# A change to a kernel

A Trainium2 kernel in Tile. Each change is traced through the code before it is run; then its result is given, and at the end why.

## The inputs

From the reference program:

~~~python
D_MODEL = 1024
BATCH = 1
SEQ = 512
DEPTH = 2
N_MEM = 256
RMS_EPS = 1e-6
N_SUBNORMS = 6
ML_HEADS = 4
ML_QK_DIM = D_MODEL // 2 // ML_HEADS
ML_V_DIM = D_MODEL // ML_HEADS
ML_CHUNK = 64
ML_GATE_CAP = 15.0
ML_IN_WIDTH = 2 * ML_HEADS * ML_QK_DIM + 2 * D_MODEL + 2 * ML_HEADS
SB_HEADS = 16
SB_HEAD_DIM = D_MODEL // SB_HEADS
SB_BLOCK = 128
XA_HEADS = 4
XA_HEAD_DIM = D_MODEL // XA_HEADS
D_FF = -(-8 * D_MODEL // (3 * 256)) * 256
N_ML_LAYERS = (DEPTH + 1) // 2
N_SB_LAYERS = DEPTH // 2
kernel_name = "hybrid_mlstm_stickbreak_memxattn_trunk"
_drawn_inputs = setup_inputs
def setup_inputs(seed: int = 0) -> dict:
    key = jax.random.key(seed)
    ks = jax.random.split(key, 16)
    def w(k, shape, fan_in):
        return jax.random.normal(k, shape, jnp.float32) * (fan_in ** -0.5)
    x = jax.random.normal(ks[0], (BATCH, SEQ, D_MODEL), jnp.float32)
    mem = jax.random.normal(ks[1], (BATCH, N_MEM, D_MODEL), jnp.float32)
    mem_norm_gain = 1.0 + 0.02 * jax.random.normal(ks[2], (D_MODEL,), jnp.float32)
    norm_gains = 1.0 + 0.02 * jax.random.normal(ks[3], (DEPTH, N_SUBNORMS, D_MODEL), jnp.float32)
    ml_w_in = w(ks[4], (N_ML_LAYERS, D_MODEL, ML_IN_WIDTH), D_MODEL)
    kb1, kb2 = jax.random.split(ks[5])
    b_in = 0.01 * jax.random.normal(kb1, (N_ML_LAYERS, ML_HEADS), jnp.float32)
    b_f = jnp.linspace(3.0, 6.0, ML_HEADS)[None, :] + 0.01 * jax.random.normal(kb2, (N_ML_LAYERS, ML_HEADS), jnp.float32)
    ml_b_gate = jnp.concatenate([b_in, b_f], axis=-1)
    ml_head_gain = 1.0 + 0.02 * jax.random.normal(ks[6], (N_ML_LAYERS, D_MODEL), jnp.float32)
    ml_w_out = w(ks[7], (N_ML_LAYERS, D_MODEL, D_MODEL), D_MODEL)
    sb_w_qkv = w(ks[8], (N_SB_LAYERS, D_MODEL, 3 * D_MODEL), D_MODEL)
    sb_w_out = w(ks[9], (N_SB_LAYERS, D_MODEL, D_MODEL), D_MODEL)
    xa_w_q = w(ks[10], (DEPTH, D_MODEL, D_MODEL), D_MODEL)
    xa_w_kv = w(ks[11], (DEPTH, D_MODEL, 2 * D_MODEL), D_MODEL)
    xa_w_o = w(ks[12], (DEPTH, D_MODEL, D_MODEL), D_MODEL)
    ffn_w_gate_up = w(ks[13], (DEPTH, D_MODEL, 2 * D_FF), D_MODEL)
    ffn_w_down = w(ks[14], (DEPTH, D_FF, D_MODEL), D_FF)
    return {"x": x, "mem": mem, "mem_norm_gain": mem_norm_gain, "norm_gains": norm_gains,
            "ml_w_in": ml_w_in, "ml_b_gate": ml_b_gate, "ml_head_gain": ml_head_gain, "ml_w_out": ml_w_out,
            "sb_w_qkv": sb_w_qkv, "sb_w_out": sb_w_out,
            "xa_w_q": xa_w_q, "xa_w_kv": xa_w_kv, "xa_w_o": xa_w_o,
            "ffn_w_gate_up": ffn_w_gate_up, "ffn_w_down": ffn_w_down}
def setup_inputs(seed=0):
    import zlib
    import numpy as np
    out = dict(_drawn_inputs(seed))
    spreads = {}
    factors = {}
    for name, (base, spread) in spreads.items():
        noise = np.random.default_rng([zlib.crc32(name.encode()), seed]).standard_normal(out[name].shape)
        drawn = base * np.exp(spread * noise) if base else spread * noise
        out[name] = __import__('jax').numpy.asarray(drawn.astype(out[name].dtype))
    for name, factor in factors.items():
        out[name] = (out[name] * factor).astype(out[name].dtype)
    return out
~~~

## The kernel

This version passes the check below. Lines that stand in the diff are not repeated here, as marked.

~~~python
import numpy as np
import concourse.bass as bass
import concourse.mybir as mybir
F32 = mybir.dt.float32
R = mybir.dt.float32r
BF16 = mybir.dt.bfloat16
I32 = mybir.dt.int32
AF = mybir.ActivationFunctionType
ALU = mybir.AluOpType
AX = mybir.AxisListType
PSUM = bass.MemoryType.PSUM
DRAM = bass.MemoryType.DRAM
P = 128
D = 1024
S = 512
NT = S // P
KD = D // P
NMEM = 256
EPS = 1e-6
MLH, MLK, MLV = 4, 128, 256
SBH, SBD = 16, 64
XAH, XAD = 4, 256
DFF = 2816
NF = DFF // P
GROUPS = ((0, 12), (12, 22))
BIG = 1e30
class Pair:
    def __init__(self, hi, lo):
        self.hi, self.lo = hi, lo
    def __getitem__(self, i):
        return Pair(self.hi[i], self.lo[i])
class Trunk:
    def __init__(self, tc, pools):
        self.tc, self.nc = tc, tc.nc
        self.pools = pools
        self.count = 0
    def tile(self, pool, shape, dt=F32, tag=None, **kw):
        self.count += 1
        return self.pools[pool].tile(list(shape), dt, tag=tag or pool, name=f"{tag or pool}_{self.count}", **kw)
    def big(self, *shape, dt=F32):
        return self.tile("s4", (P,) + shape, dt)
    def half(self, *shape, dt=F32):
# ... lines 43 to 52 stand in the diff
            nc.scalar.copy(pair.hi, src)
            nc.vector.tensor_tensor(out=pair.lo, in0=src, in1=pair.hi.bitcast(F32), op=ALU.subtract)
        else:
            nc.scalar.activation(pair.hi, src, AF.Copy, scale=scale)
            nc.vector.scalar_tensor_tensor(
                out=pair.lo, in0=src, scalar=scale, in1=pair.hi.bitcast(F32), op0=ALU.mult, op1=ALU.subtract
            )
    def mm3(self, out, a, b, start, stop, **kw):
        nc = self.nc
        nc.tensor.matmul(out, lhsT=a.lo, rhs=b.hi, start=start, stop=False, **kw)
        nc.tensor.matmul(out, lhsT=a.hi, rhs=b.lo, start=False, stop=False, **kw)
        nc.tensor.matmul(out, lhsT=a.hi, rhs=b.hi, start=False, stop=stop, **kw)
    def weight(self, src, shape):
        raw = self.tile("wr", (P,) + shape)
        self.last_load = self.nc.sync.dma_start(raw, src)
        w = Pair(self.tile("wh", (P,) + shape, R), self.tile("wl", (P,) + shape, R))
        self.split(w, raw)
        return w
    def w_fm(self, w, c):
        return self.weight(w[:, c : c + P].rearrange("(k p) c -> p k c", p=P), (KD, P))
    def w_tm(self, w, k, c):
        return self.weight(w[k * P : (k + 2) * P, c : c + 512].rearrange("(k p) c -> p k c", p=P), (2, 512))
    def proj_fm(self, out, w, h, n0, n1):
        for k in range(KD):
            self.mm3(out, w[:, k], h(k)[:, n0:n1], k == 0, k == KD - 1)
    def proj_tm(self, h, ntok, w, c0, nhalf, evac, ktiles=KD):
        for n in range(nhalf):
            ws = [self.w_tm(w, 2 * u, c0 + n * 512) for u in range(ktiles // 2)]
            for t in range(ntok):
                ps = self.acc()
                for k in range(ktiles):
                    self.mm3(ps, h(k)[:, t * P : (t + 1) * P], ws[k // 2][:, k % 2], k == 0, k == ktiles - 1)
                evac(n, t, ps)
    def rsqrt(self, y, v, n=1):
        nc = self.nc
        vh = self.small(n, tag=f"vh{n}")
        bits = self.small(n, I32, tag=f"vb{n}")
        nc.vector.tensor_scalar(out=vh, in0=v, scalar1=-0.5, scalar2=None, op0=ALU.mult)
        nc.vector.tensor_scalar(out=bits, in0=v.bitcast(I32), scalar1=1, scalar2=None, op0=ALU.logical_shift_right)
        nc.vector.tensor_scalar(
            out=y.bitcast(I32), in0=bits, scalar1=-1.0, scalar2=float(0x5F3759DF), op0=ALU.mult, op1=ALU.add
        )
        u = self.small(n, tag=f"vu{n}")
        for _ in range(3):
            if n == 1:
                nc.vector.tensor_scalar(out=u, in0=y, scalar1=y, scalar2=vh, op0=ALU.mult, op1=ALU.mult)
            else:
                nc.vector.tensor_tensor(out=u, in0=y, in1=y, op=ALU.mult)
                nc.vector.tensor_tensor(out=u, in0=u, in1=vh, op=ALU.mult)
            nc.vector.scalar_tensor_tensor(out=y, in0=u, scalar=1.5, in1=y, op0=ALU.add, op1=ALU.mult)
# ... lines 103 to 122 stand in the diff
        hi = [self.big(per, n, dt=R) for _ in range(KD // per)]
        lo = [self.big(per, n, dt=R) for _ in range(KD // per)]
        def at(k):
            return Pair(hi[k // per][:, k % per], lo[k // per][:, k % per])
        at.groups = [(g * per, Pair(hi[g], lo[g])) for g in range(KD // per)]
        at.per = per
        return at
# ... lines 130 to 136 stand in the diff
            per = min(dst.per, 4)
            for k in range(0, 4, per):
                k0, pair = dst.groups[(4 * b + k) // dst.per]
                o = 4 * b + k - k0
# ... lines 141 to 147 stand in the diff
                yg[t] = ys[t] if ys else self.big(D)
                ss[t] = self.small(2, tag="ss2")
            if ys:
                nc.vector.tensor_tensor(out=yg[t][:, sl], in0=ps, in1=ys[t][:, sl], op=ALU.add)
                self.sumsq(yg[t][:, sl], ss[t][:, n : n + 1])
                nc.vector.tensor_tensor(out=yg[t][:, sl], in0=yg[t][:, sl], in1=g_post[:, sl], op=ALU.mult)
            else:
# ... lines 155 to 164 stand in the diff
                nc.scalar.dma_start(out[t * P : (t + 1) * P], x)
                return
            if spill is not None:
                nc.scalar.dma_start(spill[t], x)
            self.prenorm(yg[t], x, g_pre)
            self.transpose_into(dst, t, yg[t])
        return evac
    def constants(self):
        nc = self.nc
        c = self.pools["c"]
        def diag(dt, name):
            m = c.tile([P, P], dt, name=name)
            nc.gpsimd.memset(m, 0.0)
            nc.gpsimd.affine_select(
                out=m, in_=m, compare_op=ALU.not_equal, fill=1.0, base=0, pattern=[[-1, P]], channel_multiplier=1
            )
            return m
        self.ident = diag(F32, "ident")
        self.ident_b = diag(BF16, "ident_b")
        self.above = c.tile([P, P], BF16, name="above")
        nc.gpsimd.memset(self.above, 0.0)
        nc.gpsimd.affine_select(
            out=self.above, in_=self.above, compare_op=ALU.is_ge, fill=BIG, base=0, pattern=[[1, P]], channel_multiplier=-1
        )
        self.strict = c.tile([P, P], BF16, name="strict")
        nc.gpsimd.memset(self.strict, 0.0)
        nc.gpsimd.affine_select(
            out=self.strict, in_=self.strict, compare_op=ALU.is_gt, fill=-BIG, base=0, pattern=[[1, P]], channel_multiplier=-1
        )
        tri = c.tile([P, P], F32, name="tri0")
        nc.gpsimd.memset(tri, -1.0)
        nc.gpsimd.affine_select(
            out=tri, in_=tri, compare_op=ALU.is_ge, fill=0.0, base=0, pattern=[[-1, P]], channel_multiplier=1
        )
        self.tri = c.tile([P, P], R, name="trir")
        nc.scalar.copy(self.tri, tri)
        ones = c.tile([P, P], F32, tag="tri0", name="tri1")
# ... lines 202 to 212 stand in the diff
        nc.gpsimd.memset(wg.hi.bitcast(F32), 0.0)
        nc.gpsimd.memset(wg.lo.bitcast(F32), 0.0)
        self.split(wg[:, :, 0:4], graw[:, :, 0:4])
        self.split(wg[:, :, 32:36], graw[:, :, 4:8])
        bias = self.small(1, tag="gbias")
        nc.gpsimd.memset(bias, 0.0)
# ... lines 219 to 231 stand in the diff
        mloc = self.half(S)
        ones = self.half(P)
        nc.gpsimd.memset(ones[0:4], 1.0)
        lap = self.big(6, P)
        mp = None
        for c in range(NT):
            sl = slice(c * P, (c + 1) * P)
            nc.vector.tensor_tensor_scan(nb[:, sl], ones[0:4], sp[0:4, sl], 0.0, ALU.mult, ALU.add)
        nc.vector.scalar_tensor_tensor(out=la, in0=th[0:4], scalar=15.0, in1=nb, op0=ALU.mult, op1=ALU.add)
        for c in range(NT):
            sl = slice(c * P, (c + 1) * P)
            init = 0.0 if mp is None else mp[0:4]
            nc.vector.tensor_tensor_scan(mloc[0:4, sl], la[:, sl], la[:, sl], init, ALU.max, ALU.max)
            if c < NT - 1:
                e = (c + 1) * P - 1
                mp = self.small(1, tag="mp")
                nc.vector.tensor_tensor(out=mp[0:4], in0=mloc[0:4, e : e + 1], in1=nb[:, e : e + 1], op=ALU.subtract)
        at = {}
        n = 0
        for i in range(1, NT):
            e = i * P - 1
            for j in range(i):
                dst = lap[0:4, n]
                src = at[(i - 1, j)] if j < i - 1 else la[:, j * P : (j + 1) * P]
                nc.vector.tensor_scalar(out=dst, in0=src, scalar1=nb[:, e : e + 1], scalar2=None, op0=ALU.subtract)
                at[(i, j)] = dst
                n += 1
        fl = self.half(S)
        nc.vector.tensor_tensor(out=fl[0:4], in0=nb, in1=mloc[0:4], op=ALU.subtract)
# ... lines 261 to 267 stand in the diff
        for n, ij in enumerate(order):
            nc.tensor.transpose(colps[:, 4 * n : 4 * n + 4], at[ij], self.ident[0:4, 0:4])
            col[ij] = cols[:, 4 * n : 4 * n + 4]
        floor = []
        for i in range(NT):
            n = 10 + i
            nc.tensor.transpose(colps[:, 4 * n : 4 * n + 4], fl[0:4, i * P : (i + 1) * P], self.ident[0:4, 0:4])
            floor.append(cols[:, 4 * n : 4 * n + 4])
        nc.vector.tensor_copy(cols, colps[:, 0:56])
        mrow = self.big(2, S)
        msel = self.big(2, S)
        for t_ in (mrow, msel):
            nc.gpsimd.memset(t_[0:4], 0.0)
        msel4 = [(mrow, 0), (mrow, 1), (msel, 0), (msel, 1)]
        for hh in range(MLH):
            t_, o = msel4[hh]
            nc.gpsimd.tensor_copy(t_[0:4, o], mloc[0:4])
            nc.gpsimd.affine_select(
                out=t_[0:4, o], in_=t_[0:4, o], compare_op=ALU.is_equal, fill=0.0, base=-hh, pattern=[[0, S]], channel_multiplier=1
            )
        v = []
        for t in range(NT):
            vt = Pair(self.big(MLH, 258, dt=R), self.big(MLH, 258, dt=R))
            nc.gpsimd.memset(vt.hi[:, :, 256:257].bitcast(F32), 1.0)
            nc.gpsimd.memset(vt.hi[:, :, 257:258].bitcast(F32), 0.0)
            nc.gpsimd.memset(vt.lo[:, :, 256:258].bitcast(F32), 0.0)
            v.append(vt)
        def evac_v(n, t, ps):
            self.split(v[t][:, 2 * n : 2 * n + 2, 0:256], ps.rearrange("p (a c) -> p a c", c=256))
        self.proj_tm(h, NT, w_in, 2 * QK, 2, evac_v)
        sd = {}
        odd = None
        for hh in range(MLH):
            qk = []
            for c in (0, QK):
                w = self.w_fm(w_in, c + hh * MLK)
                ps = self.acc()
                self.proj_fm(ps, w, h, 0, S)
                tl = self.big(2, S, dt=R)
                pr = Pair(tl[:, 0], tl[:, 1])
                self.split(pr, ps)
# ... lines 309 to 315 stand in the diff
                nc.tensor.matmul(md[:, c * P : (c + 1) * P], lhsT=self.ident_b, rhs=self.above, start=False, stop=c == NT - 1)
            main = Pair(self.big(1024, dt=R), self.big(1024, dt=R))
            if hh % 2 == 0:
                odd = self.big(4, 256, dt=R)
            sd[hh, 0], sd[hh, 3], sd[hh, 1] = main[:, 0:512], main[:, 512:640], main[:, 640:1024]
            o = 2 * (hh % 2)
            sd[hh, 2] = Pair(odd[:, o], odd[:, o + 1])
            for j in range(NT):
                wd = (NT - j) * P
                dec = self.half(S)
                for i in range(j, NT):
                    src = (md if i == j else mb)[:, i * P : (i + 1) * P]
# ... lines 328 to 334 stand in the diff
                )
# ... lines 336 to 352 stand in the diff
                nc.vector.scalar_tensor_tensor(
                    out=dh, in0=ps[:, 256:257], scalar=-1.0, in1=floor[t][:, hh : hh + 1], op0=ALU.mult, op1=ALU.max
                )
                nc.vector.tensor_tensor(out=dh, in0=ps[:, 256:257], in1=dh, op=ALU.max)
                self.sumsq(ps[:, 0:256], ss[:, hh : hh + 1])
                nums.append(ps)
            rinv, vv, y = self.small(4, tag="rinv"), self.small(4, tag="vv"), self.small(4, tag="y4")
            nc.vector.reciprocal(out=rinv, in_=den)
            nc.vector.tensor_tensor(out=vv, in0=ss, in1=rinv, op=ALU.mult)
            nc.vector.tensor_tensor(out=vv, in0=vv, in1=rinv, op=ALU.mult)
            nc.vector.tensor_scalar(out=vv, in0=vv, scalar1=1.0 / MLV, scalar2=EPS, op0=ALU.mult, op1=ALU.add)
            self.rsqrt(y, vv, 4)
            nc.vector.tensor_tensor(out=y, in0=y, in1=rinv, op=ALU.mult)
            o = self.big(D)
            for hh in range(MLH):
                sl = slice(hh * MLV, (hh + 1) * MLV)
                nc.vector.scalar_tensor_tensor(
# ... lines 370 to 436 stand in the diff
        g = self.gain(gain_row)
        dst = self.acts(NMEM)
        for t in range(NMEM // P):
# ... lines 440 to 457 stand in the diff
        v = [Pair(self.big(D, dt=R), self.big(D, dt=R)) for _ in range(NMEM // P)]
        def evac_v(n, t, ps):
            self.split(v[t][:, n * 512 : (n + 1) * 512], ps)
        self.proj_tm(m, NMEM // P, w_kv, D, 2, evac_v)
        return kt, v
    def cross(self, h, kv, w_q, w_o, finish):
        nc = self.nc
        kt, v = kv
        ot = []
        for hh in range(XAH):
            q = Pair(self.big(2, S, dt=R), self.big(2, S, dt=R))
            for c in range(2):
                ps = self.acc()
                self.proj_fm(ps, self.w_fm(w_q, hh * XAD + c * P), h, 0, S)
                self.split(q[:, c], ps)
            pr = self.big(NT, NMEM)
# ... lines 474 to 480 stand in the diff
                nc.vector.tensor_scalar(
                    out=mx[:, t : t + 1], in0=mx[:, t : t + 1], scalar1=-scale, scalar2=None, op0=ALU.mult
                )
                nc.scalar.activation(
                    pr[:, t], ps, AF.Exp, scale=scale, bias=mx[:, t : t + 1], accum_out=sm[:, t : t + 1]
                )
            nc.vector.reciprocal(out=sm, in_=sm)
            for t in range(NT):
# ... lines 489 to 500 stand in the diff
                o = self.big(2, S, dt=R)
                o = Pair(o[:, 0], o[:, 1])
                self.split(o, ps)
                ot.append(o)
        self.proj_tm(lambda k: ot[k], NT, w_o, 0, 2, finish)
# ... lines 506 to 517 stand in the diff
                pend = {0: banks[0:2], 1: banks[2:4]}
            for f in range(f0, f1):
# ... lines 520 to 530 stand in the diff
                self.split(o, s)
                a.append(o)
            last = gi == len(GROUPS) - 1
            nk = f1 - f0
            finish = finish_of(ys) if last else None
            if not last:
                ys = [self.big(D) for _ in range(NT)]
            for n in range(2):
                ps = [self.acc() for _ in range(NT)]
                head = nk - 8 if last else nk
                for k in range(0, head, 2):
                    w = self.w_tm(w_down, f0 + k, n * 512)
                    for t in range(NT):
                        for kk in (0, 1):
                            self.mm3(ps[t], a[k + kk][:, t * P : (t + 1) * P], w[:, kk], k + kk == 0, k + kk == nk - 1)
                ws = [self.w_tm(w_down, f0 + k, n * 512) for k in range(head, nk, 2)]
                for t in range(NT):
                    for k in range(head, nk):
                        self.mm3(
                            ps[t], a[k][:, t * P : (t + 1) * P], ws[(k - head) // 2][:, (k - head) % 2], k == 0, k == nk - 1
                        )
                    if last:
                        finish(n, t, ps[t])
                    else:
                        nc.scalar.copy(ys[t][:, n * 512 : (n + 1) * 512], ps[t])
def trunk_kernel(tc, x, mem, mem_norm_gain, norm_gains, ml_w_in, ml_b_gate, ml_head_gain, ml_w_out,
                 sb_w_qkv, sb_w_out, xa_w_q, xa_w_kv, xa_w_o, ffn_w_gate_up, ffn_w_down, out):
    nc = tc.nc
    from contextlib import ExitStack
# ... lines 560 to 567 stand in the diff
        k = Trunk(tc, pools)
        k.constants()
        x, mem, out = x[0], mem[0], out[0]
        depth = norm_gains.shape[0]
# ... lines 572 to 582 stand in the diff
        for layer in range(depth):
            j = layer // 2
            nxt = {}
            def after_mixer(n, t, ps):
                if not nxt:
                    nxt["m"] = k.memory(mem, mem_gain)
                    xs = []
                    for tt in range(NT):
                        xt = k.big(D)
                        with tc.issue_after(k.last_load.ins):
                            nc.sync.dma_start(xt, x[tt * P : (tt + 1) * P] if spill is None else spill[tt])
                        xs.append(xt)
                    nxt["xs"] = xs
                    nxt["h"] = k.acts()
                    nxt["f"] = k.boundary(xs, g(layer, 1), g(layer, 2), nxt["h"])
                nxt["f"](n, t, ps)
            if layer % 2 == 0:
                k.mlstm(h, ml_w_in[j], ml_b_gate[j : j + 1], ml_head_gain[j : j + 1], ml_w_out[j], after_mixer)
            else:
                k.stick(h, sb_w_qkv[j], sb_w_out[j], after_mixer)
            xs, h = nxt["xs"], nxt["h"]
            kv = k.memory_kv(nxt["m"], xa_w_kv[layer])
            nxt2 = {}
            def after_cross(n, t, ps):
                if not nxt2:
                    nxt2["h"] = k.acts()
                    nxt2["f"] = k.boundary(xs, g(layer, 3), g(layer, 4), nxt2["h"])
                nxt2["f"](n, t, ps)
            k.cross(h, kv, xa_w_q[layer], xa_w_o[layer], after_cross)
            h = nxt2["h"]
            nxt3 = {}
            def after_ffn(ys):
                if layer == depth - 1:
                    return k.boundary(xs, g(layer, 5), None, None, ys=ys, out=out)
                nxt3["h"] = k.acts()
                nxt3["x"] = [pools["dr"].tile([P, D], F32, name=f"spill{layer}_{t}", tag=f"spill{t}") for t in range(NT)]
                return k.boundary(xs, g(layer, 5), g(layer + 1, 0), nxt3["h"], ys=ys, spill=nxt3["x"])
            k.ffn(h, ffn_w_gate_up[layer], ffn_w_down[layer], after_ffn)
            if layer < depth - 1:
                h, spill = nxt3["h"], nxt3["x"]
_INS = ["x", "mem", "mem_norm_gain", "norm_gains", "ml_w_in", "ml_b_gate", "ml_head_gain", "ml_w_out",
        "sb_w_qkv", "sb_w_out", "xa_w_q", "xa_w_kv", "xa_w_o", "ffn_w_gate_up", "ffn_w_down"]
_OUTS = [((1, S, D), "float32")]
def kernel(**inputs):
    import concourse.bacc as _bacc
    import concourse.tile as _tile
    from concourse.bass_utils import run_bass_kernel_spmd as _run
    nc = _bacc.Bacc("TRN2", target_bir_lowering=False, num_devices=1)
    arrays, args = {}, []
    for name in _INS:
        a = np.ascontiguousarray(inputs[name])
        arrays[f"in_{name}_dram"] = a
        args.append(nc.dram_tensor(f"in_{name}_dram", a.shape, mybir.dt.from_np(a.dtype), kind="ExternalInput").ap())
    for i, (shape, dtype) in enumerate(_OUTS):
        dt = mybir.dt.from_np(np.dtype(dtype))
        args.append(nc.dram_tensor(f"out_{i}_dram", shape, dt, kind="ExternalOutput").ap())
    with _tile.TileContext(nc) as tc:
        trunk_kernel(tc, *args)
    r = _run(nc, [arrays], core_ids=[0])
    return r.results[0]["out_0_dram"]
~~~

## The check

Each version is built for the chip and then run in the instruction-level simulator with its race detector on. The run must end, and the outputs must be finite and agree with the reference within bounds. A version can fail by a data race, a semaphore race, a deadlock, NaN or inf, wrong values, a read of memory that it has not written, or a refusal by the build. The simulator fills memory that was never written with NaN and refuses most reads of bytes that still belong to an earlier tile. Tile gives a tile its slot at its first write; tiles of one tag take their slots in the order in which the code first writes them, while other ready work may be reordered; a deadlock over slots is found when the kernel is built.

## Change 1, to the kernel above

~~~diff
--- before.py
+++ after.py
@@ -43,10 +43,20 @@
         return self.tile("s2", (P,) + shape, dt)
     def small(self, n, dt=F32, tag="sm"):
         return self.tile("sm", (P, n), dt, tag=tag)
+    def banks(self, **groups):
+        self.rot = {k: [list(v), 0] for k, v in groups.items()}
+    def ps(self, b):
+        return self.tile("ps", (P, 512), tag=f"b{b}")
+    def turn_of(self, group):
+        r = self.rot[group]
+        r[1] += 1
+        return self.ps(r[0][(r[1] - 1) % len(r[0])])
     def acc(self):
-        return self.tile("pa", (P, 512))
-    def bank(self):
-        return self.tile("pb", (P, 512))
+        return self.turn_of("acc")
+    def work(self):
+        return self.turn_of("work")
+    def flip(self):
+        return self.turn_of("flip")
     def split(self, pair, src, scale=None):
         nc = self.nc
         if scale is None:
@@ -103,20 +113,37 @@
     def sumsq(self, src, acc):
         junk = self.half(src.shape[-1], dt=BF16)
         self.nc.scalar.activation(junk, src, AF.Square, accum_out=acc)
-    def rstd(self, ss, n):
-        v = self.small(1, tag="v")
+    def use_ln_exp(self):
+        self.ln_exp = self.nc.scalar.preload_act_table_set("natural_log_exp_and_others")
+        if self.other_set is not None:
+            self.after(self.ln_exp, self.other_set)
+    def after(self, a, b):
+        dep = mybir.DependencyInfo(mybir.DependencyClass.NoSync, mybir.DependencyReason.DATA)
+        self.tc.add_manual_dep(a.ins, b.ins.name, dep, reason="table set")
+    def rstd(self, ss, n, part=None):
+        nc = self.nc
+        y, vh = self.small(1, tag="rs"), self.small(1, tag="rsh")
+        b, bh = part if part else (self.eps, -0.5 * EPS)
+        nc.vector.tensor_scalar(out=vh, in0=ss, scalar1=-0.5 / n, scalar2=bh, op0=ALU.mult, op1=ALU.add)
+        self.after(nc.scalar.activation(y, ss, AF.Ln, scale=1.0 / n, bias=b), self.ln_exp)
+        nc.scalar.activation(y, y, AF.Exp, scale=-0.5)
+        u = self.small(1, tag="rsu")
+        nc.vector.tensor_scalar(out=u, in0=y, scalar1=y, scalar2=vh, op0=ALU.mult, op1=ALU.mult)
+        nc.vector.scalar_tensor_tensor(out=y, in0=u, scalar=1.5, in1=y, op0=ALU.add, op1=ALU.mult)
+        return y
+    def rstd_steps(self, ss, n):
+        v, y = self.small(1, tag="v"), self.small(1, tag="rs")
         self.nc.vector.tensor_scalar(out=v, in0=ss, scalar1=1.0 / n, scalar2=EPS, op0=ALU.mult, op1=ALU.add)
-        y = self.small(1, tag="rs")
         self.rsqrt(y, v)
         return y
     def gain(self, row):
         g = self.tile("g", (P, D))
         self.nc.gpsimd.dma_start(g, row.broadcast_to([P, D]))
         return g
-    def prenorm(self, out, x, g):
+    def prenorm(self, out, x, g, steps=False):
         ss = self.small(1, tag="ss")
         self.sumsq(x, ss)
-        r = self.rstd(ss, D)
+        r = self.rstd_steps(ss, D) if steps else self.rstd(ss, D)
         self.nc.vector.scalar_tensor_tensor(out=out, in0=x, scalar=r, in1=g, op0=ALU.mult, op1=ALU.mult)
     def acts(self, n=S):
         per = 1024 // n
@@ -130,7 +157,7 @@
     def transpose_into(self, dst, t, src):
         nc = self.nc
         for b in range(2):
-            ps = self.acc().rearrange("p (k c) -> p k c", c=P)
+            ps = self.flip().rearrange("p (k c) -> p k c", c=P)
             for k in range(4):
                 kk = 4 * b + k
                 nc.tensor.transpose(ps[:, k], src[:, kk * P : (kk + 1) * P], self.ident)
@@ -141,7 +168,7 @@
                 self.split(pair[:, o : o + per, t * P : (t + 1) * P], ps[:, k : k + per])
     def boundary(self, xs, g_post, g_pre, dst, ys=None, spill=None, out=None):
         nc = self.nc
-        yg, ss = {}, {}
+        yg, ss, part = {}, {}, {}
         def evac(n, t, ps):
             sl = slice(n * 512, (n + 1) * 512)
             if n == 0:
@@ -155,10 +182,16 @@
                 self.sumsq(ps, ss[t][:, n : n + 1])
                 nc.vector.tensor_tensor(out=yg[t][:, sl], in0=ps, in1=g_post[:, sl], op=ALU.mult)
             if n == 0:
+                b = self.small(2, tag="ssb")
+                for i, m in ((0, 1.0), (1, -0.5)):
+                    nc.vector.tensor_scalar(
+                        out=b[:, i : i + 1], in0=ss[t][:, 0:1], scalar1=m / D, scalar2=m * EPS, op0=ALU.mult, op1=ALU.add
+                    )
+                part[t] = (b[:, 0:1], b[:, 1:2])
+                if t == 0:
+                    self.use_ln_exp()
                 return
-            s = self.small(1, tag="ssum")
-            nc.vector.tensor_tensor(out=s, in0=ss[t][:, 0:1], in1=ss[t][:, 1:2], op=ALU.add)
-            r = self.rstd(s, D)
+            r = self.rstd(ss[t][:, 1:2], D, part[t])
             x = xs[t]
             nc.vector.scalar_tensor_tensor(out=x, in0=yg[t], scalar=r, in1=x, op0=ALU.mult, op1=ALU.add)
             if out is not None:
@@ -202,11 +235,16 @@
         nc.gpsimd.memset(ones, -1.0)
         self.nones = c.tile([P, P], R, name="nones")
         nc.scalar.copy(self.nones, ones)
+        self.eps = c.tile([P, 1], F32, name="eps")
+        nc.gpsimd.memset(self.eps, EPS)
+        self.other_set = None
+        self.use_ln_exp()
         self.onerow = c.tile([MLH, P], F32, name="onerow")
         nc.gpsimd.memset(self.onerow, 1.0)
     def mlstm(self, h, w_in, b_gate, head_gain, w_out, finish):
         nc = self.nc
         QK = MLH * MLK
+        self.banks(acc=(0, 1, 2, 3), work=(6, 7))
         graw = self.half(KD, 2 * MLH)
         nc.sync.dma_start(graw, w_in[:, 2 * QK + 2 * D :].rearrange("(k p) c -> p k c", p=P))
         wg = Pair(self.half(KD, 36, dt=R), self.half(KD, 36, dt=R))
@@ -219,13 +257,14 @@
         nc.gpsimd.dma_start(bias[0:4], b_gate[:, 0:MLH].rearrange("o h -> h o"))
         nc.gpsimd.dma_start(bias[32:36], b_gate[:, MLH:].rearrange("o h -> h o"))
         nc.vector.tensor_scalar(out=bias, in0=bias, scalar1=1.0 / 15.0, scalar2=None, op0=ALU.mult)
-        gps = self.bank()
+        gps = self.work()
         for k in range(KD):
             self.mm3(gps[0:36], wg[:, k], h(k), k == 0, k == KD - 1)
         th = self.half(S)
-        nc.scalar.activation(th[0:36], gps[0:36], AF.Tanh, scale=1.0 / 15.0, bias=bias[0:36])
+        self.other_set = nc.scalar.activation(th[0:36], gps[0:36], AF.Tanh, scale=1.0 / 15.0, bias=bias[0:36])
+        self.use_ln_exp()
         sp = self.half(S)
-        nc.scalar.activation(sp[0:4], th[32:36], AF.Exp, scale=-15.0)
+        self.after(nc.scalar.activation(sp[0:4], th[32:36], AF.Exp, scale=-15.0), self.ln_exp)
         nc.scalar.activation(sp[0:4], sp[0:4], AF.Ln, bias=1.0)
         rows = self.big(2, S)
         nb, la = rows[0:4, 0], rows[0:4, 1]
@@ -261,7 +300,7 @@
         nc.scalar.activation(fl[0:4], fl[0:4], AF.Exp)
         for i in range(NT):
             at[(i, i)] = la[:, i * P : (i + 1) * P]
-        colps = self.bank()
+        colps = self.ps(7)
         cols = self.pools["c"].tile([P, 56], F32, tag="cols", name=f"cols{self.count}")
         col = {}
         order = [(i, j) for i in range(NT) for j in range(i + 1)]
@@ -309,7 +348,7 @@
                 qk.append(pr)
             q, k = qk
             t_, o = msel4[hh]
-            mb, md = self.bank(), self.bank()
+            mb, md = self.ps(4), self.ps(5)
             nc.tensor.matmul(mb, lhsT=self.onerow, rhs=t_[0:4, o], start=True, stop=True)
             nc.tensor.matmul(md, lhsT=self.onerow, rhs=t_[0:4, o], start=True, stop=False)
             for c in range(NT):
@@ -328,7 +367,7 @@
                     nc.scalar.activation(
                         dec[:, (i - j) * P : (i - j + 1) * P], src, AF.Exp, scale=-1.0, bias=col[(i, j)][:, hh : hh + 1]
                     )
-                ps = self.bank()
+                ps = self.work()
                 self.mm3(ps[:, 0:wd], k[:, j * P : (j + 1) * P], q[:, j * P :], True, True)
                 nc.vector.scalar_tensor_tensor(
                     out=dec[:, 0:wd], in0=ps[:, 0:wd], scalar=MLK**-0.5, in1=dec[:, 0:wd], op0=ALU.mult, op1=ALU.mult
@@ -336,17 +375,12 @@
                 self.split(sd[hh, j], dec[:, 0:wd])
         hg = self.gain(head_gain)
         og = [self.big(D) for _ in range(NT)]
-        def evac_o(n, t, ps):
-            sl = slice(n * 512, (n + 1) * 512)
-            nc.scalar.activation(og[t][:, sl], ps, AF.Sigmoid)
-            nc.gpsimd.tensor_tensor(out=og[t][:, sl], in0=og[t][:, sl], in1=hg[:, sl], op=ALU.mult)
-        self.proj_tm(h, NT, w_in, 2 * QK + D, 2, evac_o)
         dst = self.acts()
-        for t in range(NT):
+        def heads(t):
             den, ss = self.small(4, tag="den"), self.small(4, tag="ss4")
             nums = []
             for hh in range(MLH):
-                ps = self.bank()
+                ps = self.work()
                 for j in range(t + 1):
                     self.mm3(ps[:, 0:258], sd[hh, j][:, (t - j) * P : (t - j + 1) * P], v[j][:, hh], j == 0, j == t)
                 dh = den[:, hh : hh + 1]
@@ -370,67 +404,128 @@
                     out=o[:, sl], in0=nums[hh][:, 0:256], scalar=y[:, hh : hh + 1], in1=og[t][:, sl], op0=ALU.mult, op1=ALU.mult
                 )
             self.transpose_into(dst, t, o)
+        def evac_o(n, t, ps):
+            sl = slice(n * 512, (n + 1) * 512)
+            self.other_set = nc.scalar.activation(og[t][:, sl], ps, AF.Sigmoid)
+            nc.gpsimd.tensor_tensor(out=og[t][:, sl], in0=og[t][:, sl], in1=hg[:, sl], op=ALU.mult)
+            if n == 1:
+                heads(t)
+        self.banks(acc=(0, 1, 2), work=(3, 4, 5, 6), flip=(7,))
+        self.proj_tm(h, NT, w_in, 2 * QK + D, 2, evac_o)
         self.proj_tm(dst, NT, w_out, 0, 2, finish)
     def stick(self, h, w_qkv, w_out, finish):
         nc = self.nc
-        self.tc.keep_in_program_order(nc.scalar.preload_act_table_set("natural_log_exp_and_others"))
+        self.banks(acc=(0, 1, 2, 7), flip=(3, 4))
         v = [Pair(self.big(D, dt=R), self.big(D, dt=R)) for _ in range(NT)]
         def evac_v(n, t, ps):
             self.split(v[t][:, n * 512 : (n + 1) * 512], ps)
         self.proj_tm(h, NT, w_qkv, 2 * D, 2, evac_v)
+        half = [slice(0, SBD), slice(SBD, P)]
+        def project(p):
+            ps = self.ps(5)
+            self.proj_fm(ps, self.w_fm(w_qkv, D + p * P), h, 0, S)
+            k, qh, ql = self.big(2, S, dt=R), self.big(2, S, dt=R), self.half(S, dt=R)
+            for e in range(2):
+                own, other = half[e], half[1 - e]
+                nc.scalar.copy(k[own, e], ps[own])
+                nc.vector.tensor_tensor(out=k[other, e], in0=ps[own], in1=k[own, e].bitcast(F32), op=ALU.subtract)
+            ps = self.ps(6)
+            self.proj_fm(ps, self.w_fm(w_qkv, p * P), h, 0, S)
+            scale = SBD**-0.5
+            for e in range(2):
+                own, other = half[e], half[1 - e]
+                nc.scalar.activation(qh[own, e], ps[own], AF.Copy, scale=scale)
+                nc.scalar.activation(qh[other, e], ps[own], AF.Copy, scale=scale)
+                nc.vector.scalar_tensor_tensor(
+                    out=ql[own], in0=ps[own], scalar=scale, in1=qh[own, e].bitcast(F32), op0=ALU.mult, op1=ALU.subtract
+                )
+            return k, qh, ql
+        def scores(bank, parts, qk):
+            k, qh, ql = qk
+            z = self.ps(bank)
+            first = None
+            for e, j, c in parts:
+                wd = (NT - j) * P
+                own = half[e]
+                zz = z[:, c : c + wd]
+                kj = slice(j * P, (j + 1) * P)
+                i = nc.tensor.matmul(
+                    zz, lhsT=k[own, e, kj], rhs=ql[own, j * P :], start=first is None, stop=False, skip_group_check=True
+                )
+                if first is None:
+                    first = i
+                else:
+                    self.after(i, first)
+                nc.tensor.matmul(zz, lhsT=k[:, e, kj], rhs=qh[:, e, j * P :], start=False, stop=False, skip_group_check=True)
+                nc.tensor.matmul(
+                    z[:, c : c + P], lhsT=self.ident_b, rhs=self.strict, start=False, stop=True, skip_group_check=True
+                )
+            return z
+        def softplus(z):
+            s = self.half(S)
+            nc.vector.tensor_scalar(out=s, in0=z, scalar1=30.0, scalar2=None, op0=ALU.min)
+            nc.scalar.activation(s, s, AF.Exp)
+            self.after(nc.scalar.activation(s, s, AF.Ln, bias=1.0), self.ln_exp)
+            nc.vector.tensor_tensor(out=s, in0=z, in1=s, op=ALU.max)
+            t = self.big(2, S, dt=R)
+            self.split(Pair(t[:, 0], t[:, 1]), s)
+            return Pair(t[:, 0], t[:, 1])
+        def subtract(z, mat, sp):
+            for part in (sp.lo, sp.hi):
+                nc.tensor.matmul(z, lhsT=mat, rhs=part, start=False, stop=True, skip_group_check=True)
+        def weights(z):
+            a, t = self.half(S), self.big(2, S, dt=R)
+            nc.scalar.activation(a, z, AF.Exp)
+            nc.scalar.activation(t[:, 0], z, AF.Exp)
+            nc.vector.tensor_tensor(out=t[:, 1], in0=a, in1=t[:, 0].bitcast(F32), op=ALU.subtract)
+            return Pair(t[:, 0], t[:, 1])
         ot = []
+        qk = project(0)
         for p in range(KD):
-            ps = self.acc()
-            self.proj_fm(ps, self.w_fm(w_qkv, p * P), h, 0, S)
-            q = self.big(2, S, dt=R)
-            q = Pair(q[:, 0], q[:, 1])
-            self.split(q, ps, scale=SBD**-0.5)
-            ps = self.acc()
-            self.proj_fm(ps, self.w_fm(w_qkv, D + p * P), h, 0, S)
-            k = self.big(2, S, dt=R)
-            k = Pair(k[:, 0], k[:, 1])
-            self.split(k, ps)
-            o = self.big(2, S, dt=R)
-            o = Pair(o[:, 0], o[:, 1])
+            zc = scores(4, ((0, 2, 0), (1, 2, 256)), qk)
+            spc = softplus(zc)
+            zb, za, spb, spa = [None, None], [None, None], [None, None], [None, None]
+            for e in range(2):
+                zb[e] = scores(2 + e, ((e, 1, 0), (e, 3, 384)), qk)
+                spb[e] = softplus(zb[e])
+                za[e] = scores(e, ((e, 0, 0),), qk)
+                spa[e] = softplus(za[e])
+            if p % 2 == 0:
+                op = self.big(2, S)
+            o = op[:, p % 2]
+            ac = None
+            for e in range(2):
+                sp1, sp3, sp2 = spb[e][:, 0:384], spb[e][:, 384:512], spc[:, e * 256 : (e + 1) * 256]
+                if e == 0:
+                    subtract(zc, self.tri, spc)
+                    subtract(zc[:, 128:256], self.nones, sp3)
+                    subtract(zc[:, 384:512], self.nones, spb[1][:, 384:512])
+                    ac = weights(zc)
+                subtract(zb[e], self.tri, spb[e])
+                subtract(zb[e][:, 128:384], self.nones, sp2)
+                subtract(zb[e][:, 256:384], self.nones, sp3)
+                ab = weights(zb[e])
+                subtract(za[e], self.tri, spa[e])
+                subtract(za[e][:, 128:512], self.nones, sp1)
+                subtract(za[e][:, 256:512], self.nones, sp2)
+                subtract(za[e][:, 384:512], self.nones, sp3)
+                aa = weights(za[e])
+                av = self.ps(7)
+                for j, a in (
+                    (2, ac[:, e * 256 : (e + 1) * 256]), (1, ab[:, 0:384]), (3, ab[:, 384:512]), (0, aa),
+                ):
+                    self.mm3(av[:, j * P :], v[j][:, p * P : (p + 1) * P], a, j == 2, j == 0, skip_group_check=True)
+                nc.scalar.copy(o[half[e]], av[half[e]])
             ot.append(o)
-            for e in range(2):
-                rows = slice(e * SBD, (e + 1) * SBD)
-                sp31, sp2, sp0 = self.big(2, S, dt=R), self.half(2, 256, dt=R), None
-                av = self.acc()
-                sps = {
-                    3: Pair(sp31[:, 0, 0:128], sp31[:, 1, 0:128]),
-                    1: Pair(sp31[:, 0, 128:512], sp31[:, 1, 128:512]),
-                    2: Pair(sp2[:, 0], sp2[:, 1]),
-                }
-                for j in range(NT - 1, -1, -1):
-                    wd = (NT - j) * P
-                    z = self.bank()[:, 0:wd]
-                    self.mm3(z, k[rows, j * P : (j + 1) * P], q[rows, j * P :], True, False, skip_group_check=True)
-                    nc.tensor.matmul(z[:, 0:P], lhsT=self.ident_b, rhs=self.strict, start=False, stop=True, skip_group_check=True)
-                    s = self.half(S)[:, 0:wd]
-                    nc.scalar.activation(s, z, AF.Abs)
-                    nc.scalar.activation(s, s, AF.Exp, scale=-1.0)
-                    nc.scalar.activation(s, s, AF.Ln, bias=1.0)
-                    nc.vector.scalar_tensor_tensor(out=s, in0=z, scalar=0.0, in1=s, op0=ALU.max, op1=ALU.add)
-                    if j == 0:
-                        sp0 = self.big(2, S, dt=R)
-                        sps[0] = Pair(sp0[:, 0], sp0[:, 1])
-                    self.split(sps[j], s)
-                    for jj in range(NT - 1, j, -1):
-                        for part in (sps[jj].lo, sps[jj].hi):
-                            nc.tensor.matmul(
-                                z[:, (jj - j) * P :], lhsT=self.nones, rhs=part, start=False, stop=True, skip_group_check=True
-                            )
-                    for part in (sps[j].lo, sps[j].hi):
-                        nc.tensor.matmul(z, lhsT=self.tri, rhs=part, start=False, stop=True, skip_group_check=True)
-                    a = self.half(S)[:, 0:wd]
-                    nc.scalar.activation(a, z, AF.Exp)
-                    ap = Pair(self.half(S, dt=R)[:, 0:wd], self.half(S, dt=R)[:, 0:wd])
-                    self.split(ap, a)
-                    self.mm3(
-                        av[:, j * P :], v[j][:, p * P : (p + 1) * P], ap, j == NT - 1, j == 0, skip_group_check=True
-                    )
-                self.split(o[rows], av[rows])
+            if p + 1 < KD:
+                qk = project(p + 1)
+        os_ = []
+        for o in ot:
+            t = self.big(2, S, dt=R)
+            os_.append(Pair(t[:, 0], t[:, 1]))
+            self.split(os_[-1], o)
+        ot = os_
+        self.banks(acc=(5, 6, 0), flip=(7,))
         self.proj_tm(lambda k: ot[k], NT, w_out, 0, 2, finish)
     def memory(self, mem, gain_row):
         nc = self.nc
@@ -440,18 +535,19 @@
             m = self.big(D)
             with self.tc.issue_after(self.last_load.ins):
                 nc.sync.dma_start(m, mem[t * P : (t + 1) * P])
-            self.prenorm(m, m, g)
+            self.prenorm(m, m, g, steps=True)
             self.transpose_into(dst, t, m)
         return dst
     def memory_kv(self, m, w_kv):
         nc = self.nc
         kt = []
+        self.banks(acc=(0, 1, 2), work=(3, 4, 5, 6), flip=(7,))
         for hh in range(XAH):
             tl = self.big(2, 2, NMEM, dt=R)
             pr = Pair(tl[:, 0], tl[:, 1])
             for c in range(2):
                 w = self.w_fm(w_kv, hh * XAD + c * P)
-                ps = self.bank()[:, 0:NMEM]
+                ps = self.work()[:, 0:NMEM]
                 self.proj_fm(ps, w, m, 0, NMEM)
                 self.split(pr[:, c], ps)
             kt.append(pr)
@@ -474,7 +570,7 @@
             mx, sm = self.small(4, tag="mx"), self.small(4, tag="xs")
             scale = XAD**-0.5
             for t in range(NT):
-                ps = self.bank()[:, 0:NMEM]
+                ps = self.work()[:, 0:NMEM]
                 for c in range(2):
                     self.mm3(ps, q[:, c, t * P : (t + 1) * P], kt[hh][:, c], c == 0, c == 1)
                 nc.vector.tensor_reduce(out=mx[:, t : t + 1], in_=ps, axis=AX.X, op=ALU.max)
@@ -489,12 +585,12 @@
                 nc.vector.tensor_scalar(out=pr[:, t], in0=pr[:, t], scalar1=sm[:, t : t + 1], scalar2=None, op0=ALU.mult)
             pt = Pair(self.big(2, S, dt=R), self.big(2, S, dt=R))
             for c in range(2):
-                ps = self.bank()
+                ps = self.flip()
                 for t in range(NT):
                     nc.tensor.transpose(ps[:, t * P : (t + 1) * P], pr[:, t, c * P : (c + 1) * P], self.ident)
                 self.split(pt[:, c], ps)
             for c in range(2):
-                ps = self.bank()
+                ps = self.work()
                 for m in range(2):
                     o0 = hh * XAD + c * P
                     self.mm3(ps, v[m][:, o0 : o0 + P], pt[:, m], m == 0, m == 1)
@@ -506,12 +602,13 @@
     def ffn(self, h, w_gu, w_down, finish_of):
         nc = self.nc
         ys = None
+        self.banks(acc=(0, 1, 2, 7), work=(3, 4, 5, 6), flip=(3, 4))
         for gi, (f0, f1) in enumerate(GROUPS):
             a = []
             pend = {}
             if gi == 0:
                 units = [self.w_fm(w_gu, c * DFF + f * P) for f in (0, 1) for c in (0, 1)]
-                banks = [self.bank() for _ in units]
+                banks = [self.work() for _ in units]
                 for n0 in (0, 256):
                     for w, ps in zip(units, banks):
                         self.proj_fm(ps[:, n0 : n0 + 256], w, h, n0, n0 + 256)
@@ -520,11 +617,11 @@
                 if f in pend:
                     gp, up = pend[f]
                 else:
-                    gp, up = self.bank(), self.bank()
+                    gp, up = self.work(), self.work()
                     self.proj_fm(gp, self.w_fm(w_gu, f * P), h, 0, S)
                     self.proj_fm(up, self.w_fm(w_gu, DFF + f * P), h, 0, S)
                 s = self.half(S)
-                nc.scalar.activation(s, gp, AF.Silu)
+                self.other_set = nc.scalar.activation(s, gp, AF.Silu)
                 nc.vector.tensor_tensor(out=s, in0=s, in1=up, op=ALU.mult)
                 o = self.big(2, S, dt=R)
                 o = Pair(o[:, 0], o[:, 1])
@@ -560,8 +657,8 @@
     with ExitStack() as es:
         pools = {}
         for name, bufs, space in (
-            ("c", 1, None), ("sm", 4, None), ("g", 2, None), ("wr", 2, None), ("wh", 5, None), ("wl", 5, None),
-            ("s2", 8, None), ("s4", 31, None), ("pa", 4, PSUM), ("pb", 4, PSUM), ("dr", 1, DRAM),
+            ("c", 1, None), ("sm", 4, None), ("g", 2, None), ("wr", 3, None), ("wh", 5, None), ("wl", 5, None),
+            ("s2", 8, None), ("s4", 31, None), ("ps", 1, PSUM), ("dr", 1, DRAM),
         ):
             kw = {} if space is None else {"space": space}
             pools[name] = es.enter_context(tc.tile_pool(name=name, bufs=bufs, **kw))
@@ -572,11 +669,12 @@
         mem_gain = mem_norm_gain.rearrange("(o d) -> o d", o=1)
         def g(layer, i):
             return k.gain(norm_gains[layer, i : i + 1])
+        k.banks(flip=(6, 7))
         g0 = g(0, 0)
         h = k.acts()
         for t in range(NT):
             xt = k.big(D)
-            nc.sync.dma_start(xt, x[t * P : (t + 1) * P])
+            (nc.sync if t == 0 else nc.scalar).dma_start(xt, x[t * P : (t + 1) * P])
             k.prenorm(xt, xt, g0)
             k.transpose_into(h, t, xt)
         spill = None
~~~

### Trace

1. The hunks in order.
- Helpers: pools `pa` and `pb` become pool `ps`, bufs 1, tags `b0` to `b7`, with `banks()` rotations.
- `rstd`: Ln, Exp and one Newton step; tags `rs`, `rsh`, `rsu`; `rstd_steps`; manual table dependencies.
- `transpose_into` uses `flip()`.
- `boundary`: tag `ssb` tile `b` written at n == 0, read at n == 1.
- `constants`: `eps`, table preload.
- `mlstm`: `gps` from `work`, `colps` on b7, `mb`/`md` on b4/b5, `heads(t)` called inside `evac_o`.
- `stick` rewritten: `project`, `scores`, `softplus`, `subtract`, `weights`, staging tile `op`.
- `memory`: `steps=True`; `memory_kv`, `cross`, `ffn`: bank groups.
- `wr` goes from 2 to 3 bufs; x loads move to the scalar queue.

2. SBUF sum per partition. `s4` 31 × 4128 (the v tile, 4 × 258 × 4) = 127968. `s2` 8 × 2048 = 16384. `g` 8192. `wr` 12288. `wh` + `wl` 40960. Subtotal 205792.
Pool `c`: ident 512, ident_b, above and strict 768, tri0 512, trir 512, nones 512, onerow 512, cols 224, eps 32, about 3584. Pool `sm`: about 23 tags × 4 × 32 = 2944. Total about 212320 against ≈208 KiB = 212992. It fits by some 670 bytes if the padding is 32 bytes per partition. The tag count is approximate.

3. `rstd` with `part`: `b[:,0]` = ss0/D + EPS, so Ln sees ss1/D + ss0/D + EPS = v. `vh` = −0.5·ss1/D + `b[:,1]` = −0.5v. Then y·(1.5 − 0.5·v·y²) is the Newton step. Tag `ssb` holds four live tiles (t = 0 to 3) in 4 slots, freed in n == 1 before the next boundary. `self.eps` is written by the memset in `constants`.

4. Manual edges: `ln_exp` after `other_set`, Ln after `ln_exp`. In `boundary`, the preload at (n = 0, t = 0) follows the last Sigmoid or Silu, traced earlier. Every edge points backward in the trace, so these edges form no cycle by themselves.

5. `mlstm` banks. `gps` takes b6 and is freed by the Tanh. `colps` on b7 is freed by `tensor_copy(cols, ...)` before the score tiles rotate 7, 6. In `heads(t)`, four `nums` take b3 to b6, flip takes b7, acc takes 0 to 2: all disjoint. `heads(t)` reads `og[t]` after both halves are written, since n = 0 covers every t first.

6. `mlstm` tag `s4` during `evac_o`, n = 1: h 8, v 8, sd main 8, odd 2, og 4 = 30, plus `o` = 31. `dst = self.acts()` has per = 2, so 4 hi + 4 lo tiles, all first written in `transpose_into(dst, 0, o)`.

Is h still live then? Its last reader is `self.mm3(ps, h(k)[:, t * P : (t + 1) * P], ...)` for n = 1, t = 3. In the old order all of `proj_tm` finished before `dst` was written. Now `heads(0)` is traced before the projections for t = 1, 2, 3.

7. Can the scheduler run those projections first? acc = (0, 1, 2): n = 0 uses 0, 1, 2, 0 and n = 1 uses 1, 2, 0, 1. Each is freed by its Sigmoid into `og[t]`, which already holds a slot. The weights `ws` need 4 of 5 `wh` slots. None of this depends on `heads`.
While the `dst` writes are blocked, other ready work proceeds, h frees 8 slots, and `dst` takes them. Within `s4` the first-write order is `og`, `o`(0), `dst`, `o`(1). At the peak, v 8 + sd 10 + og 3 + `o` 1 + dst 8 = 30. No cycle arises.

8. `after_mixer` at (0, 0) of the `w_out` projection: dst 8 + memory acts 4 + m + xs 4 + yg 4, later the new h 8 as dst drains. This has the same shape as before. `memory` transposes go through flip b7 and acc 0 to 2, with no long-lived holder.

9. `stick` tag `s4` at p = 6. Live are h 8, v 8, `op` 4 (`op` for p = 6 is first written at the end of e = 0), k and qh 2, softplus tiles 5: 26 before `weights`.
- e = 0: ac 27, ab 28, then spb[0] and spa[0] are freed by the za[0] subtracts, aa taken, `op` added.
- e = 1 runs lower.
- `project(7)` adds 2 after k and qh were freed by the last scores.
The peak is under 31. In `s2`, ql plus transients stays below 8.

10. `stick` banks: zc b4, zb b2/b3, za b0/b1, project b5/b6, av b7. Each z tag's previous tile is released by `weights` and b7's by the copy in the same trip; those of b5/b6 are released inside `project`. The output projection uses acc 5, 6, 0 and flip 7.

11. Written bits in `scores`. The first matmul has `start=True`. The Trainium skill, PSUM — Partial Sum Buffer, states that this clears the bits of the whole bank on the written quadrants, and that a later matmul without it overwrites where the bit is clear. The second part is ordered by `self.after(i, first)`, so it overwrites columns 256: or 384: and cannot be wiped.
For `av`: j = 2 starts on columns 256:512. j = 1 overwrites 128:256 and adds to the rest, j = 3 adds, j = 0 overwrites 0:128. The j = 1, 3 and 0 writes overlap j = 2's columns, so the data dependency orders them.

12. Row tiles. For zc, part (0, 2, 0) uses rows 0:64 and part (1, 2, 256) uses `k[own, e, kj]` on rows 64:128, both in bank 4. The same page warns that different row tiles must not write one bank at once.
In trace order two full 128-row matmuls lie between them. But the manual edge ties part two only to `first`, and its columns are disjoint from those two matmuls. All operands are ready together, and the queue order that Tile gives two TensorE instructions in one bank of one tile should keep them between. The old code had separate banks per head, so this access is new. The risk stays open.

13. `project` values. `k[own,e]` = hi, `k[other,e]` = lo, and qh is hi on both halves. The full matmul gives hi·hi + lo·hi, and the 64-row one gives hi·lo. The subtract has one PSUM and one SBUF input, both starting at `own`, with the output shifted by 64. In `ql`, all operands sit at `own`. All 128 rows are written.

14. `softplus`: max(z, ln(1 + exp(min(z, 30)))) equals softplus. Masked z = −1e30 gives exp 0, ln 1 = 0, so s = 0, and the weight is exp(−1e30) = 0, finite.
Carries: zc[:,128:256] (head 0, queries 384:) takes sp3. zb[:,128:384] (queries 256:512) takes sp2, and 256:384 takes sp3. za takes sp1, sp2, sp3 at 128, 256, 384. `tri` over the whole bank acts per column. All sp tiles are formed before the subtracts in the trace, and each softplus reads its z before the subtracts write it, ordered by read-then-write on z.

15. `ffn`: the four down-projection `ps` take 0, 1, 2, 7 in rotation, and flip uses 3, 4, free once gate-up ends. The rotation for n = 1 reuses banks freed by n = 0 evacuations. `cross` uses flip b7 for single short tiles.

16. Weighing: no fault is certain. The open risks are the SBUF margin of step 2, the slot pressure of step 7, and the shared bank b4 of step 12. The riskiest new access is the rows-64:128 matmul into b4. Its accumulation is closed by `self.after(i, first)`, and full-row matmuls are traced between the two row tiles. The forecast is a pass.

Verdict before the run: it passes the check (chance of passing: 62 in 100).

### Result

The version failed with a data race.

~~~text
PsumBankConflict: PSUM bank conflict (core 0): PE WRITE(b4_1135_6690) and the earlier PE WRITE(b4_1135_6690) both use PSUM bank 6, partitions 0-31, and nothing orders them: the earlier instruction is PE instruction #3968 and engine PE is only synchronized with PE instructions through #3958. PSUM collision: two Tensor Engine matmuls from different row tiles (stationary operands at SBUF partitions 0 and 64, tiling mode 64x128) write the same PSUM bank quadrant (partitions 0-127 and 0-127) without ordering. The PE array runs different row tiles of one tiling mode concurrently; on trn2 this is NRT error 1004 (PSUM_COLLISION) at 4 or more fp32 columns per matmul and silently wrong sums at 1-2 columns.
Prior Instruction I-6691 :  PE Matmult wait:S[DVE_49]>=748 out=[dt.float32@b4_1135_6690_set:[[512, 128], [1, 256]]] in=[dt.float32r@s2_1130_6648_set+256:[[512, 64], [1, 256]], dt.float32r@s4_1128_6646_set+256:[[1024, 64], [1, 128]]] start_tensor_calc=True stop_tensor_calc=False tile_size=(64, 128) tile_position=(0, 0) 
Current Instruction I-6694 :  PE Matmult wait:S[DVE_49]>=750 out=[dt.float32@b4_1135_6690_set+256:[[512, 128], [1, 256]]] in=[dt.float32r@s2_1130_6648_set+33024:[[512, 64], [1, 256]], dt.float32r@s4_1128_6646_set+66304:[[1024, 64], [1, 128]]] start_tensor_calc=False stop_tensor_calc=False tile_size=(64, 128) tile_position=(64, 0) 
~~~

## Trying a fix

Step 12 found this fault. I-6691 and I-6694 are the `ql` matmuls of zc's parts `(0, 2, 0)` and `(1, 2, 256)`: partitions 0 and 64, one tile `b4_1135_6690`, PSUM bank 6. In Tile, the full-row matmuls and `self.after(i, first)` give queue order only. Both need one row tile.

~~~diff
--- before.py
+++ after.py
@@ -425,9 +425,12 @@
             ps = self.ps(5)
             self.proj_fm(ps, self.w_fm(w_qkv, D + p * P), h, 0, S)
-            k, qh, ql = self.big(2, S, dt=R), self.big(2, S, dt=R), self.half(S, dt=R)
+            k, qh = self.big(2, S, dt=R), self.big(2, S, dt=R)
+            ql = [self.half(S, dt=R) for _ in range(2)]
             for e in range(2):
-                own, other = half[e], half[1 - e]
-                nc.scalar.copy(k[own, e], ps[own])
-                nc.vector.tensor_tensor(out=k[other, e], in0=ps[own], in1=k[own, e].bitcast(F32), op=ALU.subtract)
+                own = half[e]
+                nc.scalar.copy(k[half[0], e], ps[own])
+                if e == 1:
+                    nc.scalar.copy(k[own, e], ps[own])
+                nc.vector.tensor_tensor(out=k[half[1], e], in0=ps[own], in1=k[own, e].bitcast(F32), op=ALU.subtract)
             ps = self.ps(6)
             self.proj_fm(ps, self.w_fm(w_qkv, p * P), h, 0, S)
@@ -438,5 +441,5 @@
                 nc.scalar.activation(qh[other, e], ps[own], AF.Copy, scale=scale)
                 nc.vector.scalar_tensor_tensor(
-                    out=ql[own], in0=ps[own], scalar=scale, in1=qh[own, e].bitcast(F32), op0=ALU.mult, op1=ALU.subtract
+                    out=ql[e][half[0]], in0=ps[own], scalar=scale, in1=qh[own, e].bitcast(F32), op0=ALU.mult, op1=ALU.subtract
                 )
             return k, qh, ql
@@ -447,9 +450,8 @@
             for e, j, c in parts:
                 wd = (NT - j) * P
-                own = half[e]
                 zz = z[:, c : c + wd]
                 kj = slice(j * P, (j + 1) * P)
                 i = nc.tensor.matmul(
-                    zz, lhsT=k[own, e, kj], rhs=ql[own, j * P :], start=first is None, stop=False, skip_group_check=True
+                    zz, lhsT=k[half[0], e, kj], rhs=ql[e][half[0], j * P :], start=first is None, stop=False, skip_group_check=True
                 )
                 if first is None:
~~~

Every 64-row matmul now starts at partition 0, so bank b4 sees one row tile. For head 1, `k` holds hi on rows 0:64 and lo on 64:128, with hi rewritten in place as lo; `qh` is hi on both, so the sums are unchanged. Tag `s2` gains one long-lived tile, two of 8 slots in all, and no bytes. A fault hidden behind the first stop, in the later stick or layer code, is the main risk. Chance of passing: 80 in 100.

The patched version passed the check.

The pass bears out the cause: it is a cure, since `zc` keeps both heads in one tile but every 64-row matmul of `stick` now reads partitions 0 to 63. It gives up any overlap of the two row tiles and adds a `nc.scalar.copy` per `project` call and an `s2` tile per pair. "Bank b4" in the forecast is a tag; the message places it in bank 6. "Both need one row tile" is stricter than the rule: a completion wait between the two, or a PSUM tile for each, would also remove the conflict. The patched version was not run on a chip.

## Why change 1 failed

The rule that decides the case: two row tiles of one tiling mode that write one PSUM bank quadrant need synchronization. The message gives it, and the Trainium skill, PSUM — Partial Sum Buffer, leaves it to software; disjoint columns do not help.

The passing kernel also used 64-row matmuls, but each `z = self.bank()[:, 0:wd]` served a single head, and a slot passed on only after its readers finished.

On a chip, overlapping writes of 256 columns give error 1004. Whether full-row matmuls issued in between prevent the overlap was not run.

The trace in hindsight. Step 12 named the pair and the rule, then step 16 passed over it because "full-row matmuls are traced between the two row tiles". That counted intervening matmuls as synchronization. The printed `after` builds `DependencyClass.NoSync`, and Tile gives two TensorE instructions in one bank of one tile queue order only, so no printed line makes the second wait for the first to complete.

Step 12's "All operands are ready together" is false: `ql` is written per head, and the waits are 748 and 750.

Step 12's "both in bank 4" read a tag as a physical bank; the message places `b4` in bank 6.

Step 9's list adds to 27, not 26. The figure 26 holds with three `op` tiles.

Step 8's "`memory` transposes go through flip b7 and acc 0 to 2" is false: `transpose_into` takes its banks from `flip()` alone. Step 1's "x loads move to the scalar queue" holds only for t = 1 to 3; the load for t = 0 stays on `nc.sync`. Neither bears on the failure.

To carry over. When a change packs outputs of matmuls from different row tiles of one tiling mode (stationary operands at different SBUF partitions, such as 0 and 64) into one quadrant of one PSUM bank, look for a completion wait or an explicit drain between them, a separate PSUM tile per row tile, or operands laid out so that all of them start at one partition. A `NoSync` edge, disjoint columns and matmuls traced in between do not count as that wait.
